# A change to a kernel

A Trainium2 kernel in raw Bass. Each change is traced through the code before it is run; then its result is given, and at the end why.

## The inputs

From the reference program:

~~~python
D_MODEL = 1024
BATCH = 1
SEQ = 256
DEPTH = 2
CHUNK = 64
CONV_W = 512
CONV_K = 31
SGU_W = 512
SGU_GROUPS = 4
SGU_CHUNK = 128
ATTN_HEADS = 8
ATTN_HEAD_DIM = 64
ATTN_W = ATTN_HEADS * ATTN_HEAD_DIM
ATTN_LEFT_CHUNKS = 8
ATTN_BAND = (ATTN_LEFT_CHUNKS + 1) * CHUNK
REL_MIN = -(CHUNK - 1)
REL_MAX = 128
N_REL = REL_MAX - REL_MIN + 1
N_BRANCH = 3
N_IN = 2 * CONV_W + 2 * SGU_W + 3 * ATTN_W + N_BRANCH * D_MODEL
D_FF = 2816
N_EXPERTS = 8
TOP_K = 2
D_FF_EXPERT = 3584
N_DENSE = (DEPTH + 1) // 2
N_MOE = DEPTH // 2
EPS = 1e-6
NEG_INF = -1e30
kernel_name = "hybrid_conv_sgu_chunkattn_moe_trunk"
_drawn_inputs = setup_inputs
def setup_inputs(seed: int = 0) -> dict:
    key = jax.random.key(seed)
    ks = iter(jax.random.split(key, 32))
    def nrm(shape, scale):
        return jax.random.normal(next(ks), shape, jnp.float32) * scale
    L, D = DEPTH, D_MODEL
    return {
        "x": nrm((BATCH, SEQ, D), 1.0),
        "mix_norm_g": 1.0 + nrm((L, D), 0.02),
        "w_in": nrm((L, D, N_IN), D ** -0.5),
        "b_gate": nrm((L, N_BRANCH * D), 0.02),
        "conv_dw_w": nrm((L, CONV_K, CONV_W), CONV_K ** -0.5),
        "conv_dw_b": nrm((L, CONV_W), 0.02),
        "conv_ln_g": 1.0 + nrm((L, CONV_W), 0.02),
        "conv_ln_b": nrm((L, CONV_W), 0.02),
        "conv_out_w": nrm((L, CONV_W, D), CONV_W ** -0.5),
        "sgu_ln_g": 1.0 + nrm((L, SGU_W), 0.02),
        "sgu_ln_b": nrm((L, SGU_W), 0.02),
        "sgu_ws": nrm((L, SGU_GROUPS, SGU_CHUNK, SGU_CHUNK), SGU_CHUNK ** -0.5),
        "sgu_bs": 1.0 + nrm((L, SGU_GROUPS, SGU_CHUNK), 0.02),
        "sgu_out_w": nrm((L, SGU_W, D), SGU_W ** -0.5),
        "attn_rel_bias": nrm((L, ATTN_HEADS, N_REL), 0.1),
        "attn_out_w": nrm((L, ATTN_W, D), ATTN_W ** -0.5),
        "w_out": nrm((L, D, D), D ** -0.5),
        "ffn_norm_g": 1.0 + nrm((L, D), 0.02),
        "ffn_w_gate": nrm((N_DENSE, D, D_FF), D ** -0.5),
        "ffn_w_up": nrm((N_DENSE, D, D_FF), D ** -0.5),
        "ffn_w_down": nrm((N_DENSE, D_FF, D), D_FF ** -0.5),
        "moe_router": nrm((N_MOE, D, N_EXPERTS), D ** -0.5),
        "moe_w_gate": nrm((N_MOE, N_EXPERTS, D, D_FF_EXPERT), D ** -0.5),
        "moe_w_up": nrm((N_MOE, N_EXPERTS, D, D_FF_EXPERT), D ** -0.5),
        "moe_w_down": nrm((N_MOE, N_EXPERTS, D_FF_EXPERT, D), D_FF_EXPERT ** -0.5),
        "final_norm_g": 1.0 + nrm((D,), 0.02),
    }
def setup_inputs(seed=0):
    import zlib
    import numpy as np
    out = dict(_drawn_inputs(seed))
    spreads = {}
    factors = {'b_gate': 4.015, 'attn_rel_bias': 3.887, 'final_norm_g': 2.814}
    for name, (base, spread) in spreads.items():
        noise = np.random.default_rng([zlib.crc32(name.encode()), seed]).standard_normal(out[name].shape)
        drawn = base * np.exp(spread * noise) if base else spread * noise
        out[name] = __import__('jax').numpy.asarray(drawn.astype(out[name].dtype))
    for name, factor in factors.items():
        out[name] = (out[name] * factor).astype(out[name].dtype)
    return out
~~~

## The kernel

This version passes the check below. Parts that the changes do not touch are left out, as marked.

~~~python
from contextlib import ExitStack
import concourse.bass as bass
from concourse import mybir
F32 = mybir.dt.float32
F32R = mybir.dt.float32r
I32 = mybir.dt.int32
U32 = mybir.dt.uint32
ACT = mybir.ActivationFunctionType
ALU = mybir.AluOpType
AX = mybir.AxisListType
P = 128
D, T, L = 1024, 256, 2
KD, NT = D // P, T // P
CW, TAPS, CG = 512, 31, 4
HEADS, HD = 8, 64
CHUNK, N_REL = 64, 192
FT = 2816 // P
NE, FE = 8, 3584
NJ = FE // 512
# ... lines 20 to 22 left out
UNIT = 1024
RAW, SPLIT, AHEAD = 12, 6, 5
MIX_UNITS, FFN_UNITS, MOE_UNITS = 72, 3 * FT, 12 * NJ
MIX_A, FFN_A = 44, 2 * FT
MIX_BASE = [0, MIX_UNITS + FFN_UNITS]
FFN_BASE = MIX_UNITS
MOE_BASE = MIX_BASE[1] + MIX_UNITS
A_BASE = [0, MIX_A + FFN_A]
FFN_A_BASE = MIX_A
# ... lines 32 to 39 stand in the diff
    return constant if turn is None else turn * stride + constant
# ... lines 41 to 57 left out
def trunk(nc, x, w_in, conv_out_w, sgu_out_w, attn_out_w, w_out, ffn_w_gate, ffn_w_up, ffn_w_down,
          moe_router, moe_w_gate, moe_w_up, moe_w_down, params, sgu_ln_g, sgu_ln_b, sgu_wsT, sgu_bs,
          rel_reversed, ffn_norm_g, final_norm_g, out):
    with ExitStack() as ctx:
# ... lines 62 to 65 left out
        raw = sb("raw", [P, RAW, UNIT])
# ... lines 67 to 70 left out
        br_ab = sb("br_ab", [P, 4096], F32R)
        br_c = sb("br_c", [P, 2048], F32R)
        xT_hi = x_hi[:, :].rearrange("p (k t) -> p k t", k=KD)
        xT_lo = x_lo[:, :].rearrange("p (k t) -> p k t", k=KD)
# ... lines 75 to 83 stand in the diff
        fh_lo = br_c[:, 512:1024].rearrange("p (b t) -> p b t", b=2)
        tok_hi = x_hi[:, :].rearrange("p (i d) -> p i d", i=NT)
        tok_lo = x_lo[:, :].rearrange("p (i d) -> p i d", i=NT)
        slot_parts = [quarter(br_ab, 0, KD), quarter(br_ab, 1, KD)]
        ye_hi, ye_lo = br_ab[:, 2048:3072], br_ab[:, 3072:4096]
        eh_hi = br_c[:, 0:512].rearrange("p (k t) -> p k t", k=4)
        eh_lo = br_c[:, 512:1024].rearrange("p (k t) -> p k t", k=4)
        pick = br_c[:, 1024:1280].rearrange("p (i s) -> p i s", i=NT)
        pickT = br_c[:, 1280:1536]
# ... lines 93 to 104 left out
        qT = sb("qT", [P, 4, T])
        kT = sb("kT", [P, 4, T])
        v_att = sb("v_att", [P, NT, ATTN_W := HEADS * HD])
        bias_t = sb("bias_t", [P, HEADS, 2 * P])
        routeT = bias_t[:, :, :]
        probs = sb("probs", [P, 4 * 384])
        S = probs[:, 0:768].rearrange("p (b n) -> p b n", b=2)
# ... lines 112 to 118 stand in the diff
        e_sl, e_h = uT[:, 0:2, :].rearrange("p a t -> p (a t)"), uT[:, 2:4, :].rearrange("p a t -> p (a t)")
        f_sl, f_h = uT[:, 0:2, :], uT[:, 2:4, :]
        g_ffn_b = qT[:, :, :].rearrange("p a t -> p (a t)")
        g_fin_b = kT[:, :, :].rearrange("p a t -> p (a t)")
# ... lines 123 to 125 left out
        par = sb("par", [P, L * C_LAYER])
        par_half = sb("par_half", [P, L * C_LAYER])
# ... lines 128 to 147 left out
        raw_loaded = [sem(f"raw_loaded{n}") for n in range(RAW)]
        hi_made, lo_made, unit_used = sem("hi_made"), sem("lo_made"), sem("unit_used")
        a_read = [sem("bank0_read"), sem("bank1_read")]
# ... lines 151 to 153 left out
        sgu_par, sgu_mask = sem("sgu_par"), sem("sgu_mask")
        rel_in, rel_out, bias_in, bias_ready = (
            sem("rel_in"), sem("rel_out"), sem("bias_in"), sem("bias_ready"))
        bias_turned, bias_read = sem("bias_turned"), sem("bias_read")
# ... lines 158 to 160 left out
        conv_v, conv_p = sem("conv_v"), sem("conv_p")
        tap_made, tap_added = sem("tap_made"), sem("tap_added")
        mean_made, centred, squared, var_made, conv_norm, conv_act, conv_y, conv_hi_s, conv_lo_s = (
            sem("mean_made"), sem("centred"), sem("squared"), sem("var_made"), sem("conv_norm"),
            sem("conv_act"), sem("conv_y"), sem("conv_hi"), sem("conv_lo"))
        vn_ready, mix_made, um_ready, um_hi, um_lo = (
            sem("vn_ready"), sem("mix_made"), sem("um_ready"), sem("um_hi"), sem("um_lo"))
        s_made, s_read, s_max, s_exp, p_ready, pt_made, pt_read, o_made, o_hi, o_lo = (
            sem("s_made"), sem("s_read"), sem("s_max"), sem("s_exp"), sem("p_ready"),
            sem("pt_made"), sem("pt_read"), sem("o_made"), sem("o_hi"), sem("o_lo"))
        mrg_ready, mrg_hi_s, mrg_lo_s = sem("mrg_ready"), sem("mrg_hi"), sem("mrg_lo")
# ... lines 172 to 177 left out
        pick_ready, gathered, slots_a, slots_v = (
            sem("pick_ready"), sem("gathered"), sem("slots_a"), sem("slots_v"))
        pickT_made, pickT_read = sem("pickT_made"), sem("pickT_read")
# ... lines 181 to 187 left out
        def pcol(layer, c, n=1, half=False):
# ... lines 189 to 191 left out
        def _(sp):
            def load(u, view, src, turn=None):
                if u >= RAW:
                    sp.wait_ge(lo_made, at(u - RAW + 1, turn, 12))
                dst = raw[:, u % RAW, :]
                if view > 1:
                    dst = dst.rearrange("p (k n) -> p k n", k=view)
# ... lines 199 to 201 left out
            def load_mix(layer):
# ... lines 203 to 205 left out
                def columns(c):
                    nonlocal u
                    load(u, KD, w[:, :, c:c + P])
                    u += 1
# ... lines 210 to 214 left out
                for c in range(CG):
                    columns(CW + c * P)
                    columns(c * P)
# ... lines 218 to 227 stand in the diff
                        for m in range(2):
                            columns(3584 + (BRANCH_GATE[b] + 2 * pair + m) * P)
# ... lines 230 to 246 left out
            def load_expert(rnd, e):
# ... lines 248 to 251 left out
                def one(view, src):
                    nonlocal u
                    sp.wait_ge(lo_made, at(u - RAW + 1, e, MOE_UNITS))
                    dst = raw[:, u % RAW, :]
# ... lines 256 to 266 left out
                down(NJ - 1)
            load_mix(0)
            load_ffn(0, down=False)
            with sp.Fori(0, 5) as turn:
# ... lines 271 to 273 left out
            load(FFN_BASE + FFN_UNITS - 1, 1, wd[FT - 1])
# ... lines 275 to 292 stand in the diff
                sp.dma_start(o[i], xn_tok[:, i, :]).then_inc(out_stored, 16)
            sp.wait_ge(out_stored, 16 * NT)
        @block.scalar
        def _(act):
            order = Order(act, act_step)
            def split_hi(u, turn=None, stride=12):
                act.wait_ge(raw_loaded[u % RAW], at(16 * (u // RAW + 1), turn, 16 * stride // RAW))
                if u >= SPLIT or turn is not None:
                    act.wait_ge(unit_used, at(u - SPLIT + 1, turn, stride))
                act.activation(whi[:, u % SPLIT, :], raw[:, u % RAW, :], ACT.Copy).then_inc(hi_made, 1)
# ... lines 303 to 315 left out
            def mix(layer):
                base, heads, y0 = MIX_BASE[layer], HEADS * layer, Y_USES * layer
                uses0 = A_BASE[layer] // 2
                def used(u):
                    act.wait_ge(unit_used, base + u + 1)
                def tap(k):
                    if k == 0:
                        act.wait_ge(a_read[1], uses0 + 4)
                    if k >= 3:
                        act.wait_ge(tap_added, (TAPS - 1) * layer + k - 2)
                    for c in (2, 3):
                        dst = tap_prod[:, k % 2, c - 2, :] if k else cacc[:, c, :]
                        act.activation(dst, cin[:, c, k:k + T], ACT.Copy,
                                       scale=pcol(layer, C_CONVW + TAPS * c + k)).then_inc(tap_made, 1)
# ... lines 330 to 336 stand in the diff
                        c = u // 2
                        if c >= 2:
                            act.wait_ge(a_read[1], uses0 + c - 1)
                        used(u)
                        act.activation(sig[:, c % 2, :], bank[0][:, 0:T], ACT.Tanh, scale=0.5)\
                           .then_inc(a_read[0], 1)
                    elif 8 <= u < 12:
                        used(u)
                        act.activation(uT[:, u - 8, :], bank[u % 2][:, 0:T], ACT.Gelu).then_inc(a_read[u % 2], 1)
                    elif u == 15:
                        used(u)
                        for i in range(NT):
# ... lines 349 to 363 stand in the diff
                        act.wait_ge(um_ready, layer + 1)
                        act.activation(sgu_hi, um, ACT.Copy).then_inc(um_hi, 1)
                    for b in range(3):
                        g = u - BRANCH_UNIT[b]
                        if 0 <= g < 12 and g % 3 < 2:
# ... lines 369 to 373 left out
                            act.activation(gate_t[:, yi % 2, m % 2, :], bank[parity][:, 0:T], ACT.Tanh,
                                           scale=0.5, bias=pcol(layer, C_GATEB + BRANCH_GATE[b] + m, half=True))\
                               .then_inc(a_read[parity], 1)
                    for hd in range(HEADS):
                        s = SLOT_OF_HEAD[hd]
# ... lines 379 to 385 left out
                        if u == s + 3:
                            act.wait_ge(pt_made, heads + hd + 1)
# ... lines 388 to 412 stand in the diff
                        pair = (u - BRANCH_UNIT[2]) // 3
                        act.wait_ge(mrg_ready, 4 * layer + pair + 1)
                        act.activation(mrg_hi[:, 2 * pair:2 * pair + 2, :], merged[:, 2 * pair:2 * pair + 2, :],
                                       ACT.Copy, scale=0.5).then_inc(mrg_hi_s, 1)
            def ffn_silu(f, turn=None):
                u = FFN_BASE + (2 + 3 * (f - 1) if f else 0)
                act.wait_ge(unit_used, at(u + 1, turn, 12))
                if f >= 2 or turn is not None:
                    act.wait_ge(a_read[1], at(FFN_A_BASE // 2 + f - 1, turn, 4))
                act.activation(f_sl[:, f % 2, :], bank[0][:, 0:T], ACT.Silu).then_inc(a_read[0], 1)
            def ffn_hi(f, turn=None):
                act.wait_ge(a_read[1], at(FFN_A_BASE // 2 + f + 1, turn, 4))
                if f >= 2 or turn is not None:
                    act.wait_ge(unit_used, at(FFN_BASE + 2 + 3 * (f - 2) + 3, turn, 12))
                act.activation(fh_hi[:, f % 2, :], f_h[:, f % 2, :], ACT.Copy).then_inc(fh_hi_s, 1)
            def ffn_step(f, turn=None):
                u = FFN_BASE + 2 + 3 * (f - 1)
                split_hi(u + AHEAD, turn)
                split_hi(u + 1 + AHEAD, turn)
# ... lines 432 to 441 stand in the diff
                    if j < NJ and q == 3:
                        c = NJ * (NE * rnd) + j
                        act.wait_ge(unit_used, at(u0 + k + 1, e, MOE_UNITS))
                        act.wait_ge(a_read[1], at(MOE_A_USES + c, e, NJ))
                        act.activation(e_sl, bank[0][:, :], ACT.Silu).then_inc(a_read[0], 1)
                    if j == 1 and q == 8:
# ... lines 448 to 456 stand in the diff
            def expert_hi(rnd, e, j):
                act.wait_ge(eh_made, at(NJ * NE * rnd + j + 1, e, NJ))
                act.activation(eh_hi, bank[2][:, :], ACT.Copy).then_inc(eh_hi_s, 1)
            def gather_read(n, e=None, rounds=(0, 2)):
                for r in rounds:
                    act.wait_ge(gathered, at(4 * n + r + 1, e, 4))
                    act.activation(slot_parts[r // 2][:, 0:4, :], bank[3][:, :], ACT.Copy).then_inc(slots_a, 1)
            norm_sums(0)
            for u in range(AHEAD):
                split_hi(u)
# ... lines 467 to 480 left out
            split_hi(FFN_BASE + FFN_UNITS - 1 + AHEAD)
# ... lines 482 to 488 left out
            for k in range(4):
                act.wait_ge(xt_made, 4 * 3 + k + 1)
                act.activation(routeT[:, 2 * k:2 * k + 2, :], bank[4 + k][:, :].rearrange("p (a t) -> p a t", a=2),
# ... lines 492 to 506 stand in the diff
                               accum_out=small[:, i:i + 1]).then_inc(sumsq, 1)
        @block.vector
        def _(dve):
            order = Order(dve, dve_step)
            def split_lo(u, turn=None, stride=12):
                dve.wait_ge(hi_made, at(u + 1, turn, stride))
                dve.tensor_tensor(wlo[:, u % SPLIT, :], raw[:, u % RAW, :], whi[:, u % SPLIT, :],
                                  ALU.subtract).then_inc(lo_made, 1)
# ... lines 515 to 518 left out
            def rsqrt_steps(order, sums, scale, ready=None):
                last = [0, 0]
# ... lines 521 to 580 left out
            def mix(layer):
                base, heads, y0 = MIX_BASE[layer], HEADS * layer, Y_USES * layer
                uses0 = A_BASE[layer] // 2
# ... lines 584 to 600 left out
                taps_done = 0
                for u in range(MIX_UNITS):
                    split_lo(base + u + AHEAD)
                    if u < 8 and u % 2:
                        c = u // 2
                        dve.wait_ge(a_read[0], uses0 + c + 1)
                        used(u)
# ... lines 608 to 614 stand in the diff
                    if u == 15:
# ... lines 616 to 627 left out
                    if u == 18:
                        dve.wait_ge(mix_made, layer + 1)
                        for g in range(4):
                            src = bank[2 + g // 2][:, (g % 2) * T:(g % 2 + 1) * T].rearrange("p (n t) -> p n t", n=2)
                            dst = um[:, g, :].rearrange("p (n t) -> p n t", n=2)
# ... lines 633 to 642 left out
                    for hd in range(HEADS):
                        s, two, par2 = SLOT_OF_HEAD[hd], hd % 2, 2 * (hd % 2)
                        if u == s:
# ... lines 646 to 651 left out
                            dve.scalar_tensor_tensor(S[:, two, 256:384], bank[4][:, 256:384], HD ** -0.5,
                                                     bias_t[:, hd, P:], ALU.mult, ALU.add).then_inc(s_read, 1)
                            dve.wait_ge(s_read, heads + hd + 1)
                            for q, (a, b) in enumerate(((0, 256), (256, 384))):
                                ins = dve.tensor_reduce(small[:, 8 + par2 + q:9 + par2 + q], S[:, two, a:b],
# ... lines 657 to 661 left out
                        if u == s + 1:
                            dve.wait_ge(s_exp, 2 * (heads + hd + 1))
                            order.link(dve.reciprocal(small[:, 16 + par2:18 + par2], small[:, 12 + par2:14 + par2]))
                            for q, (a, b) in enumerate(((0, 256), (256, 384))):
# ... lines 666 to 697 stand in the diff
                    for b in range(3):
                        g = u - BRANCH_UNIT[b]
                        if 0 <= g < 12 and g % 3 == 2:
                            pair, yi = g // 3, 4 * b + g // 3
                            a_uses = uses0 + 10 + 4 * b + pair + 1
                            dve.wait_ge(a_read[0], a_uses)
                            dve.wait_ge(a_read[1], a_uses)
                            used(u)
                            y = bank[2 + yi % 2][:, :].rearrange("p (m t) -> p m t", m=2)
                            dst = merged[:, 2 * pair:2 * pair + 2, :]
                            tmp = dst if b == 0 else mtmp
                            if b == 2 and pair:
                                dve.wait_ge(mrg_ready, 4 * layer + pair)
# ... lines 711 to 728 left out
            def ffn_mul(f, turn=None):
                u = FFN_BASE + (2 + 3 * (f - 1) if f else 0) + 1
                dve.wait_ge(unit_used, at(u + 1, turn, 12))
                dve.wait_ge(a_read[0], at(FFN_A_BASE // 2 + f + 1, turn, 4))
                dve.tensor_tensor(f_h[:, f % 2, :], f_sl[:, f % 2, :], bank[1][:, 0:T], ALU.mult)\
                   .then_inc(a_read[1], 1)
# ... lines 735 to 738 left out
            def ffn_step(f, turn=None):
                u = FFN_BASE + 2 + 3 * (f - 1)
                split_lo(u + AHEAD, turn)
                split_lo(u + 1 + AHEAD, turn)
                ffn_mul(f, turn)
# ... lines 744 to 753 stand in the diff
                                            ALU.is_equal, ALU.mult)
                    ins.then_inc(pick_ready, 1)
            def gather_read(n, e=None, rounds=(1, 3)):
                for r in rounds:
                    dve.wait_ge(gathered, at(4 * n + r + 1, e, 4))
                    dve.tensor_copy(slot_parts[r // 2][:, 4:8, :],
                                    bank[6][:, :].rearrange("p (k s) -> p k s", k=4)).then_inc(slots_v, 1)
            def expert_lo(rnd, e, j):
                dve.wait_ge(eh_hi_s, at(NJ * NE * rnd + j + 1, e, NJ))
                dve.tensor_tensor(eh_lo, bank[2][:, :].rearrange("p (k s) -> p k s", k=4), eh_hi,
                                  ALU.subtract).then_inc(eh_lo_s, 1)
            def spread_add(n, q, e):
                i, half = divmod(q, 2)
                dve.wait_ge(spread, at(4 * n + q + 1, e, 4))
                part = h[:, i, half * 512:(half + 1) * 512]
# ... lines 769 to 778 stand in the diff
                    if j == 1 and q in (0, 1):
                        spread_add(NE * rnd, q + 2, e)
                    if 0 < j < NJ and q == 2:
                        expert_lo(rnd, e, j - 1)
                    if j < NJ and q == 7:
                        c = NJ * NE * rnd + j
# ... lines 785 to 796 stand in the diff
                    dve.tensor_tensor(ye_lo[:, part], bank[4 + n][:, :], ye_hi[:, part], ALU.subtract)\
                       .then_inc(ye_lo_s, 1)
            dve.wait_ge(par_loaded, 16)
            dve.tensor_scalar(par_half[:, :], par[:, :], 0.5, None, ALU.mult).then_inc(par_ready, 1)
            order.mark(dve.memset(cin[:, :, 0:TAPS - 1], 0.0))
            norm_scale(0)
            for u in range(AHEAD):
                split_lo(u)
# ... lines 805 to 855 left out
            order.link(dve.tensor_scalar(small[:, 45:46], small[:, 44:45], float(P), None, ALU.is_gt))
# ... lines 857 to 871 stand in the diff
                dve.wait_ge(last_spread, q + 1)
# ... lines 873 to 876 left out
            last = Order(dve, final_step)
            sums = [small[:, i:i + 1] for i in range(NT)]
            for i in rsqrt_steps(last, sums, 1.0 / D, lambda i: dve.wait_ge(sumsq, 2 * 4 + i + 1)):
# ... lines 880 to 882 left out
        def _(pe):
            def unit(u, view, turn=None, stride=12):
                pe.wait_ge(lo_made, at(u + 1, turn, stride))
# ... lines 886 to 906 left out
            def mix(layer):
                base, heads, y0 = MIX_BASE[layer], HEADS * layer, Y_USES * layer
                uses0 = A_BASE[layer] // 2
# ... lines 910 to 940 left out
                        extras(u + n)
# ... lines 942 to 948 stand in the diff
                    ins.then_inc(unit_used, 1)
# ... lines 950 to 960 left out
                def scores(hd):
# ... lines 962 to 969 stand in the diff
                    pe.matmul(bank[4][:, 256:384], qT[r, i, 0:P], kT[r, i, 0:P], start=True, stop=True)\
# ... lines 971 to 992 left out
                def turn_bias(r):
                    pe.wait_ge(bias_ready, layer + 1)
                    if r >= 2:
                        pe.wait_ge(bias_read, 4 * layer + r - 1)
                    pe.matmul(bank[4 + r % 2][:, :], anti[:, :], bias_t[:, 2 * r:2 * r + 2, :],
                              start=True, stop=True).then_inc(bias_turned, 1)
# ... lines 999 to 1011 stand in the diff
                        if u == SLOT_OF_HEAD[hd]:
# ... lines 1013 to 1019 stand in the diff
# ... lines 1020 to 1061 left out
            def gather(n, e, rounds):
                for r in rounds:
                    pe.wait_ge(pick_ready, at(2 * n + 2, e, 2))
                    if r % 2 == 0 and (n or e is not None or r):
                        pe.wait_ge(slots_a, at(2 * n + r // 2, e, 2))
                    if r % 2 == 1 and (n or e is not None or r > 1):
                        pe.wait_ge(slots_v, at(2 * n + r // 2, e, 2))
                    src, b = (tok_hi, tok_lo)[r // 2], bank[3] if r % 2 == 0 else bank[6]
                    for q in range(4):
                        k = 4 * (r % 2) + q
                        for i in range(NT):
                            ins = pe.matmul(b[:, q * P:(q + 1) * P], src[:, i, k * P:(k + 1) * P],
                                            pick[:, i, :], start=i == 0, stop=i == NT - 1)
                    ins.then_inc(gathered, 1)
            def spread_round(n, q, e=None, done=(spread, spread_read)):
# ... lines 1077 to 1080 left out
                for s, y in enumerate((ye_hi, ye_lo)):
# ... lines 1082 to 1088 stand in the diff
                    u += 1
                    return unit(u - 1, view, e, MOE_UNITS)
                def turn_hidden(j):
                    pe.wait_ge(a_read[1], at(MOE_A_USES + NJ * NE * rnd + j + 1, e, NJ))
# ... lines 1093 to 1095 left out
                def down(j):
                    for k in range(4):
                        w = take(1)
                        if k == 0:
                            pe.wait_ge(eh_lo_s, at(NJ * NE * rnd + j + 1, e, NJ))
                        for n in range(2):
                            c = slice(n * 512, (n + 1) * 512)
# ... lines 1103 to 1110 stand in the diff
                        for q in range(4):
# ... lines 1112 to 1119 left out
                        if j == 0:
                            if b == 0:
                                pe.wait_ge(ye_lo_s, at(2 * NE * rnd + 1, e, 2))
                                pe.wait_ge(pickT_read, at(NE * rnd + 1, e, 1))
                            spread_round(NE * rnd, 2 * b, e)
                            spread_round(NE * rnd, 2 * b + 1, e)
                    if j == 1:
                        pe.wait_ge(spread_read, at(4 * NE * rnd + 4, e, 4))
# ... lines 1128 to 1139 stand in the diff
            mix(0)
# ... lines 1141 to 1144 left out
            with pe.Fori(0, 5) as turn:
                for f in range(2, 6):
                    ffn_step(f, turn)
            ffn_down(FT - 1, FFN_BASE + FFN_UNITS - 1, last=True)
# ... lines 1149 to 1167 left out
            pe.wait_ge(flag_ready, 1)
# ... lines 1169 to 1180 stand in the diff
                experts(1)
# ... lines 1182 to 1184 left out
        def _(pool):
            order = Order(pool, pool_step)
            pool.dma_start(par[:, :], params).then_inc(par_loaded, 16)
# ... lines 1188 to 1204 left out
            def layer_params(layer):
# ... lines 1206 to 1216 left out
                pool.memset(bias_t[64:128, :, 192:256], NEG).then_inc(bias_ready, 1)
                pool.wait_ge(bias_ready, layer + 1)
            def conv_taps(layer):
                for k in range(1, TAPS):
                    pool.wait_ge(tap_made, 2 * (TAPS * layer + k + 1))
                    if k > 1:
                        pool.wait_ge(tap_added, (TAPS - 1) * layer + k - 1)
                    pool.tensor_tensor(cacc[:, 2:4, :], cacc[:, 2:4, :], tap_prod[:, k % 2, :, :], ALU.add)\
                        .then_inc(tap_added, 1)
                pool.wait_ge(tap_added, (TAPS - 1) * (layer + 1))
                pool.wait_ge(par_loaded, 16)
# ... lines 1228 to 1240 stand in the diff
            order.mark(pool.iota(iota_i[:, :], [[1, P]], base=0, channel_multiplier=0))
# ... lines 1242 to 1246 left out
def kernel(**inputs):
# ... lines 1248 to 1252 left out
    def columns(v):
        return v.reshape(-1, P).T
    par = []
    for layer in range(L):
# ... lines 1257 to 1281 left out
~~~

## The check

Each version is built for the chip and then run in the instruction-level simulator with its race detector on. The run must end, and the outputs must be finite and agree with the reference within bounds. A version can fail by a data race, a semaphore race, a deadlock, NaN or inf, wrong values, a read of memory that it has not written, or a refusal by the build. The simulator fills memory that was never written with NaN and refuses most reads of bytes that still belong to an earlier tile.

## Change 1, to the kernel above

~~~diff
--- before.py
+++ after.py
@@ -32,8 +32,9 @@
 MOE_A_USES = (A_BASE[1] + MIX_A) // 2
 Y_USES = 9
 BRANCH_UNIT = [28, 40, 52]
-BRANCH_GATE = [8, 0, 16]
-SLOT_OF_HEAD = [28 + 2 * h for h in range(HEADS)]
+BRANCH_GATE = [8, 16, 0]
+SLOT_OF_HEAD = [21 + 2 * h for h in range(HEADS)]
+OUT_OF_HEAD = [max(28, 21 + 2 * h + 6 - h % 2) for h in range(HEADS)]
 C_MIXG, C_GATEB, C_CONVW, C_CONVB, C_LNG, C_LNB, C_FFNG = 0, 8, 32, 156, 160, 164, 168
 C_LAYER = 176
 def at(constant, turn, stride):
@@ -75,9 +76,9 @@
         def quarter(a, n, k):
             return a[:, n * 1024:(n + 1) * 1024].rearrange("p (k t) -> p k t", k=k)
         sgu_hi, sgu_lo = quarter(br_ab, 0, 4), quarter(br_ab, 1, 4)
-        conv_hi, conv_lo = quarter(br_ab, 2, 4), quarter(br_ab, 3, 4)
-        attn_hi, attn_lo = quarter(br_c, 0, 4), quarter(br_c, 1, 4)
-        branch_parts = [(sgu_hi, sgu_lo), (conv_hi, conv_lo), (attn_hi, attn_lo)]
+        attn_hi, attn_lo = quarter(br_ab, 2, 4), quarter(br_ab, 3, 4)
+        conv_hi, conv_lo = quarter(br_c, 0, 4), quarter(br_c, 1, 4)
+        branch_parts = [(sgu_hi, sgu_lo), (attn_hi, attn_lo), (conv_hi, conv_lo)]
         mrg_hi = br_ab[:, 0:2048].rearrange("p (k t) -> p k t", k=KD)
         mrg_lo = br_ab[:, 2048:4096].rearrange("p (k t) -> p k t", k=KD)
         fh_hi = br_c[:, 0:512].rearrange("p (b t) -> p b t", b=2)
@@ -112,7 +113,7 @@
         pT = probs[:, 768:1536].rearrange("p (b n) -> p b n", b=2)
         ln_gb = probs[:, 0:1024].rearrange("p (b n) -> p b n", b=2)
         stat = sb("stat", [P, 4, T])
-        sig, mtmp = stat[:, 0:2, :], stat[:, 0:2, :]
+        sig, mtmp = stat[:, 0:2, :], qT[:, 0:2, :]
         tap_prod = stat[:, :, :].rearrange("p (b c) t -> p b c t", b=2)
         bs_b = sb("bs_b", [P, 4, P])
         wsT = sb("wsT", [P, 4, P])
@@ -218,10 +219,11 @@
                 for c in range(4):
                     columns(1024 + c * P)
                 rows(1536)
-                for c in range(8):
+                for c in range(4):
                     columns(2048 + c * P)
+                    columns(2560 + c * P)
                 rows(3072)
-                outs = [sgu_out_w, conv_out_w, attn_out_w]
+                outs = [sgu_out_w, attn_out_w, conv_out_w]
                 for b in range(3):
                     wo = outs[b][layer].rearrange("(k p) n -> p k n", p=P)
                     for pair in range(4):
@@ -275,18 +277,11 @@
             load_mix(1)
             with sp.Fori(0, NE) as e:
                 load_expert(0, e)
-            def no_units(rnd):
-                for u in range(MOE_BASE + MOE_UNITS * NE * rnd, MOE_BASE + MOE_UNITS * NE * rnd + AHEAD):
-                    sp.wait_ge(lo_made, u - RAW + 1)
-                    sp.dma_start(raw[0:1, u % RAW, 0:P], params[0:1, 0:P]).then_inc(raw_loaded[u % RAW], 16)
             sp.wait_ge(flag_ready, 1)
             again = sp.value_load(flag[0:1, 0:1], min_val=0, max_val=1)
             with sp.If(again > 0):
                 with sp.Fori(0, NE) as e:
                     load_expert(1, e)
-                no_units(2)
-            with sp.If(again < 1):
-                no_units(1)
             o = out.rearrange("b (i p) d -> (b i) p d", p=P)
             for i in range(NT):
                 sp.wait_ge(out_ready, i + 1)
@@ -330,7 +325,7 @@
                 taps_done = 0
                 for u in range(MIX_UNITS):
                     split_hi(base + u + AHEAD)
-                    while u >= 8 and taps_done < min(TAPS, 2 + (u - 8) * 4 // 3):
+                    while u >= 8 and taps_done < min(TAPS, u - 7):
                         tap(taps_done)
                         taps_done += 1
                     if u < 8 and u % 2 == 0:
@@ -349,15 +344,15 @@
                             act.activation(v_tok[:, i, :], bank[2 + i][:, :], ACT.Gelu).then_inc(y_read[i], 1)
                     elif 16 <= u < 24:
                         used(u)
-                        dst = (qT if u < 20 else kT)[:, u % 4, :]
+                        dst = (kT if u % 2 else qT)[:, (u - 16) // 2, :]
                         act.activation(dst, bank[u % 2][:, 0:T], ACT.Copy).then_inc(a_read[u % 2], 1)
                     elif u == 27:
                         used(u)
                         for i in range(NT):
                             act.activation(v_att[:, i, :], bank[2 + i][:, :], ACT.Copy).then_inc(y_read[i], 1)
-                    if 20 <= u < 24:
-                        act.wait_ge(bias_turned, 4 * layer + u - 19)
-                        act.activation(bias_t[:, 2 * (u - 20):2 * (u - 20) + 2, :],
+                    if 16 <= u < 20:
+                        act.wait_ge(bias_turned, 4 * layer + u - 15)
+                        act.activation(bias_t[:, 2 * (u - 16):2 * (u - 16) + 2, :],
                                        bank[4 + u % 2][:, :].rearrange("p (a t) -> p a t", a=2),
                                        ACT.Copy).then_inc(bias_read, 1)
                     if u == 19:
@@ -388,25 +383,25 @@
                             if hd >= 2:
                                 act.wait_ge(o_made, heads + hd - 1)
                             act.activation(pT[:, hd % 2, :], bank[6][:, 0:384], ACT.Copy).then_inc(pt_read, 1)
-                        if u == s + 5 and hd % 2:
+                        if u == OUT_OF_HEAD[hd] and hd % 2:
                             act.wait_ge(o_made, heads + hd + 1)
                             act.activation(attn_hi[:, hd // 2, :], bank[7][:, 0:T], ACT.Copy).then_inc(o_hi, 1)
-                    if u == 33:
+                    if u == 43:
                         act.wait_ge(centred, layer + 1)
                         act.activation(csq, cacc[:, :, :], ACT.Square).then_inc(squared, 1)
-                    if u == 37:
+                    if u == 46:
                         act.wait_ge(conv_norm, layer + 1)
                         for c in range(CG):
                             order.mark(act.activation(csq[:, c, :], cacc[:, c, :], ACT.Tanh,
                                                       scale=pcol(layer, C_LNG + c, half=True),
                                                       bias=pcol(layer, C_LNB + c, half=True)))
-                    if u == 38:
+                    if u == 47:
                         act.wait_ge(act_step, order.value())
                         for c in range(CG):
                             act.activation(cacc[:, c, :], cacc[:, c, :], ACT.Identity,
                                            scale=pcol(layer, C_LNG + c), bias=pcol(layer, C_LNB + c))\
                                .then_inc(conv_act, 1)
-                    if u == 40:
+                    if u == 49:
                         act.wait_ge(conv_y, layer + 1)
                         act.activation(conv_hi, cacc[:, :, :], ACT.Copy, scale=0.5).then_inc(conv_hi_s, 1)
                     if u >= BRANCH_UNIT[2] and (u - BRANCH_UNIT[2]) % 3 == 2 and u < 64:
@@ -432,10 +427,11 @@
                 ffn_silu(f, turn)
                 split_hi(u + 2 + AHEAD, turn)
                 ffn_hi(f, turn)
-            def expert(rnd, e):
+            def expert(rnd, e, last=False):
                 u0 = MOE_BASE + MOE_UNITS * NE * rnd
                 for k in range(MOE_UNITS):
-                    split_hi(u0 + k + AHEAD, e, MOE_UNITS)
+                    if not last or k + AHEAD < MOE_UNITS:
+                        split_hi(u0 + k + AHEAD, e, MOE_UNITS)
                     j, q = (0, k) if k < 8 else ((k - 8) // 12 + 1, (k - 8) % 12)
                     if j < NJ and q == 1 and j:
                         expert_hi(rnd, e, j - 1)
@@ -448,9 +444,11 @@
                         act.wait_ge(pickT_made, at(NE * rnd + 1, e, 1))
                         act.activation(pickT, bank[7][:, 0:T], ACT.Copy).then_inc(pickT_read, 1)
                     if j == NJ - 1 and q == 7:
-                        gather_read(9 * rnd + 1, e, (0,))
+                        if not last:
+                            gather_read(NE * rnd + 1, e, (0,))
                         expert_hi(rnd, e, NJ - 1)
-                        gather_read(9 * rnd + 1, e, (2,))
+                        if not last:
+                            gather_read(NE * rnd + 1, e, (2,))
                 act.wait_ge(unit_used, at(u0 + MOE_UNITS, e, MOE_UNITS))
                 for n in range(2):
                     act.activation(ye_hi[:, n * 512:(n + 1) * 512], bank[4 + n][:, :], ACT.Copy).then_inc(ye_hi_s, 1)
@@ -492,15 +490,18 @@
                                ACT.Copy).then_inc(route_read, 1)
             act.wait_ge(gap_ready, 2)
             act.activation(small[:, 24:26], small[:, 20:22], ACT.Exp).then_inc(gap_exp, 1)
-            gather_read(0)
-            with act.Fori(0, NE) as e:
-                expert(0, e)
+            def experts(rnd):
+                gather_read(NE * rnd)
+                with act.Fori(0, NE - 1) as e:
+                    expert(rnd, e)
+                expert(rnd, NE - 1, last=True)
+            experts(0)
             act.wait_ge(flag_ready, 1)
             again = act.value_load(flag[0:1, 0:1], min_val=0, max_val=1)
             with act.If(again > 0):
-                gather_read(9)
-                with act.Fori(0, NE) as e:
-                    expert(1, e)
+                for u in range(AHEAD):
+                    split_hi(MOE_BASE + MOE_UNITS * NE + u)
+                experts(1)
             for i in range(NT):
                 act.wait_ge(last_spread_read, 2 * i + 2)
                 act.activation(xn_tok[:, i, :], h[:, i, :], ACT.Square,
@@ -608,7 +609,7 @@
                         dve.scalar_tensor_tensor(cin[:, c, TAPS - 1:], sig[:, c % 2, :], 1.0, bank[1][:, 0:T],
                                                  ALU.add, ALU.mult).then_inc(a_read[1], 1)
                     if u >= 4 and taps_done < 2 * (TAPS + 1):
-                        pace = 0 if u == 15 else 1 if 12 <= u <= 18 else 3
+                        pace = 0 if u == 15 else 3 if u < 12 else 1 if u <= 18 else 2
                         for _ in range(min(pace, 2 * (TAPS + 1) - taps_done)):
                             tap(taps_done)
                             taps_done += 1
@@ -666,32 +667,32 @@
                                 dve.tensor_scalar(S[:, two, a:b], S[:, two, a:b],
                                                   small[:, 16 + par2 + q:17 + par2 + q], None, ALU.mult)\
                                    .then_inc(p_ready, 1)
-                        if u == s + 5 and two:
+                        if u == OUT_OF_HEAD[hd] and two:
                             dve.wait_ge(o_hi, (heads + hd + 1) // 2)
                             dve.tensor_tensor(attn_lo[:, hd // 2, :], bank[7][:, 0:T], attn_hi[:, hd // 2, :],
                                               ALU.subtract).then_inc(o_lo, 1)
-                    if u == 32:
+                    if u == 42:
                         dve.wait_ge(mean_made, layer + 1)
                         dve.tensor_tensor(cacc[:, :, :], cacc[:, :, :],
                                           bank[5][:, 0:T].unsqueeze(1).to_broadcast([P, CG, T]),
                                           ALU.subtract).then_inc(centred, 1)
-                    if u == 34:
+                    if u == 44:
                         dve.wait_ge(var_made, layer + 1)
                         v_st, y_st, t_st = stat[:, 0, :], stat[:, 1, :], stat[:, 2, :]
                         order.link(dve.tensor_scalar(v_st, bank[5][:, T:2 * T], EPS, None, ALU.add))
                         order.link(dve.tensor_scalar(y_st.bitcast(I32), v_st.bitcast(I32), -0.5, RSQRT_SEED,
                                                      ALU.mult, ALU.add))
                         newton(v_st, y_st, t_st)
-                    if u == 36:
+                    if u == 45:
                         newton(v_st, y_st, t_st)
                         newton(v_st, y_st, t_st)
                         dve.tensor_tensor(cacc[:, :, :], cacc[:, :, :],
                                           stat[:, 1:2, :].to_broadcast([P, CG, T]), ALU.mult).then_inc(conv_norm, 1)
-                    if u == 39:
+                    if u == 48:
                         dve.wait_ge(conv_act, CG * (layer + 1))
                         dve.scalar_tensor_tensor(cacc[:, :, :], csq, 1.0, cacc[:, :, :], ALU.add, ALU.mult)\
                            .then_inc(conv_y, 1)
-                    if u == 40:
+                    if u == 50:
                         dve.wait_ge(conv_hi_s, layer + 1)
                         dve.scalar_tensor_tensor(conv_lo, cacc[:, :, :], 0.5, conv_hi, ALU.mult, ALU.subtract)\
                            .then_inc(conv_lo_s, 1)
@@ -744,10 +745,8 @@
                 split_lo(u + 2 + AHEAD, turn)
                 ffn_lo(f, turn)
             def build_pick(n, e=None):
-                if e is not None:
-                    dve.wait_ge(pickT_made, at(n - n // 9, e, 1))
-                elif n == 0:
-                    dve.wait_ge(pickT_read, 1)
+                if n:
+                    dve.wait_ge(pickT_made, at(n, e, 1))
                 for i in range(NT):
                     c = bass.ds(at(0 if e is None else 1, e, 1), 1)
                     ins = dve.tensor_scalar(pick[:, i, :], iota, slot[:, i, c], chosen[:, i, c],
@@ -769,10 +768,11 @@
                 c = bass.ds(at(0, e, 1), 1)
                 dve.scalar_tensor_tensor(part, bank[6 + q % 2][:, :], weight[:, i, c], part,
                                          ALU.mult, ALU.add).then_inc(spread_read, 1)
-            def expert(rnd, e):
+            def expert(rnd, e, last=False):
                 u0 = MOE_BASE + MOE_UNITS * NE * rnd
                 for k in range(MOE_UNITS):
-                    split_lo(u0 + k + AHEAD, e, MOE_UNITS)
+                    if not last or k + AHEAD < MOE_UNITS:
+                        split_lo(u0 + k + AHEAD, e, MOE_UNITS)
                     j, q = (0, k) if k < 8 else ((k - 8) // 12 + 1, (k - 8) % 12)
                     if j == 0 and q in (4, 5):
                         spread_add(NE * rnd, q - 4, e)
@@ -785,12 +785,14 @@
                         dve.wait_ge(unit_used, at(u0 + k + 1, e, MOE_UNITS))
                         dve.wait_ge(a_read[0], at(MOE_A_USES + c + 1, e, NJ))
                         dve.tensor_tensor(e_h, e_sl, bank[1][:, :], ALU.mult).then_inc(a_read[1], 1)
-                    if j == 2 and q == 0:
-                        build_pick(9 * rnd + 1, e)
+                    if j == 2 and q == 0 and not last:
+                        build_pick(NE * rnd + 1, e)
                     if j == NJ - 1 and q == 7:
-                        gather_read(9 * rnd + 1, e, (1,))
+                        if not last:
+                            gather_read(NE * rnd + 1, e, (1,))
                         expert_lo(rnd, e, NJ - 1)
-                        gather_read(9 * rnd + 1, e, (3,))
+                        if not last:
+                            gather_read(NE * rnd + 1, e, (3,))
                 for n in range(2):
                     dve.wait_ge(ye_hi_s, at(2 * NE * rnd + n + 1, e, 2))
                     part = slice(n * 512, (n + 1) * 512)
@@ -857,15 +859,18 @@
             dve.tensor_copy(flag[:, :], small[:, 45:46]).then_inc(flag_ready, 1)
             def experts(rnd):
                 order.link(dve.tensor_scalar(slot[:, :, :], rank[:, :, :], float(-P * rnd), None, ALU.add))
-                build_pick(9 * rnd)
-                gather_read(9 * rnd)
-                with dve.Fori(0, NE) as e:
+                build_pick(NE * rnd)
+                gather_read(NE * rnd)
+                with dve.Fori(0, NE - 1) as e:
                     expert(rnd, e)
+                expert(rnd, NE - 1, last=True)
             experts(0)
             dve.wait_ge(flag_ready, 1)
             again = dve.value_load(flag[0:1, 0:1], min_val=0, max_val=1)
             with dve.If(again > 0):
                 order.link(dve.tensor_copy(weight[:, :, 0:1], weight[:, :, NE:NE + 1]))
+                for u in range(AHEAD):
+                    split_lo(MOE_BASE + MOE_UNITS * NE + u)
                 experts(1)
             for q in range(4):
                 i, half = divmod(q, 2)
@@ -942,7 +947,7 @@
                 def y_unit(u, b, pair):
                     yi = 4 * b + pair
                     w = unit(base + u, 4)
-                    pe.wait_ge([um_lo, conv_lo_s, o_lo][b], [layer + 1, layer + 1, 4 * layer + 4][b])
+                    pe.wait_ge([um_lo, o_lo, conv_lo_s][b], [layer + 1, 4 * layer + 4, layer + 1][b])
                     pe.wait_ge(y_read[yi % 2], y0 + 3 + yi // 2)
                     for m in range(2):
                         ins = turned(bank[2 + yi % 2][:, m * T:(m + 1) * T], w, m * P, branch_parts[b], 4)
@@ -962,8 +967,9 @@
                     r, i = slice(64 * (hd % 2), 64 * (hd % 2) + 64), hd // 2
                     if hd == 0:
                         pe.wait_ge(bias_read, 4 * (layer + 1))
-                        pe.wait_ge(a_read[0], uses0 + 10)
-                        pe.wait_ge(a_read[1], uses0 + 10)
+                    if r.start == 0:
+                        pe.wait_ge(a_read[0], uses0 + 7 + i)
+                        pe.wait_ge(a_read[1], uses0 + 7 + i)
                     if heads + hd:
                         pe.wait_ge(s_read, heads + hd)
                     pe.matmul(bank[4][:, 0:256], qT[r, i, P:T], kT[r, i, :], start=True, stop=True)
@@ -999,13 +1005,13 @@
                 def extras(u):
                     if u == 18:
                         sgu_mix()
-                    if 20 <= u < 24:
-                        turn_bias(u - 20)
-                    if u == 32:
+                    if 16 <= u < 20:
+                        turn_bias(u - 16)
+                    if u == 42:
                         pe.wait_ge(conv_v, 2 * (layer + 1))
                         pe.wait_ge(conv_p, 2 * (layer + 1))
                         channel_mean(cacc, 0).then_inc(mean_made, 1)
-                    if u == 34:
+                    if u == 44:
                         pe.wait_ge(squared, layer + 1)
                         channel_mean(csq, T).then_inc(var_made, 1)
                     for hd in range(HEADS):
@@ -1013,7 +1019,7 @@
                             scores(hd)
                         if u == SLOT_OF_HEAD[hd] + 3:
                             turn_p(hd)
-                        if u == SLOT_OF_HEAD[hd] + 6 - hd % 2:
+                        if u == OUT_OF_HEAD[hd]:
                             head_out(hd)
                 for u in range(12):
                     a_unit(u)
@@ -1082,7 +1088,7 @@
                     ins = pe.matmul(bank[6 + q % 2][:, :], pickT[:, i * P:(i + 1) * P], y[:, c],
                                     start=s == 0, stop=s == 1)
                 ins.then_inc(done[0], 1)
-            def expert(rnd, e):
+            def expert(rnd, e, last=False):
                 u = MOE_BASE + MOE_UNITS * NE * rnd
                 def take(view):
                     nonlocal u
@@ -1103,8 +1109,8 @@
                             ins = product(bank[4 + n][:, :], [eh_hi[:, k, :], eh_lo[:, k, :]],
                                           [w[0][:, 0, c], w[1][:, 0, c]], j == 0 and k == 0, j == NJ - 1 and k == 3)
                         ins.then_inc(unit_used, 1)
-                pe.wait_ge(slots_a, at(2 * (9 * rnd) + 2, e, 2))
-                pe.wait_ge(slots_v, at(2 * (9 * rnd) + 2, e, 2))
+                pe.wait_ge(slots_a, at(2 * NE * rnd + 2, e, 2))
+                pe.wait_ge(slots_v, at(2 * NE * rnd + 2, e, 2))
                 for j in range(NJ):
                     for b in range(2):
                         pe.wait_ge(a_read[b], at(MOE_A_USES + NJ * NE * rnd + j, e, NJ))
@@ -1128,12 +1134,13 @@
                         for i in range(NT):
                             ins = pe.transpose(bank[7][:, i * P:(i + 1) * P], pick[:, i, :].bitcast(F32), ident[:, :])
                         ins.then_inc(pickT_made, 1)
-                    if j == NJ - 1:
-                        gather(9 * rnd + 1, e, (0, 1))
+                    if j == NJ - 1 and not last:
+                        gather(NE * rnd + 1, e, (0, 1))
                     if j:
                         down(j - 1)
                 turn_hidden(NJ - 1)
-                gather(9 * rnd + 1, e, (2, 3))
+                if not last:
+                    gather(NE * rnd + 1, e, (2, 3))
                 down(NJ - 1)
             pe.wait_ge(consts, 3)
             norm_turn(0)
@@ -1169,12 +1176,12 @@
             def experts(rnd):
                 if rnd:
                     pe.wait_ge(spread_read, 4 * NE * rnd)
-                gather(9 * rnd, None, range(4))
-                with pe.Fori(0, NE) as e:
+                gather(NE * rnd, None, range(4))
+                with pe.Fori(0, NE - 1) as e:
                     expert(rnd, e)
+                expert(rnd, NE - 1, last=True)
                 pe.wait_ge(ye_lo_s, 2 * NE * (rnd + 1) + 1)
                 pe.wait_ge(pickT_read, NE * (rnd + 1) + 1)
-                pe.wait_ge(slots_v, 2 * 9 * (rnd + 1))
             experts(0)
             again = pe.value_load(flag[0:1, 0:1], min_val=0, max_val=1)
             with pe.If(again > 0):
@@ -1228,13 +1235,14 @@
                 for c in (2, 3):
                     pool.tensor_scalar(cacc[:, c, :], cacc[:, c, :], 0.5, pcol(layer, C_CONVB + c),
                                        ALU.mult, ALU.add).then_inc(conv_p, 1)
+                pool.wait_ge(conv_p, 2 * (layer + 1))
             layer_params(0)
             conv_taps(0)
             pool.wait_ge(um_lo, 1)
             pool.wait_ge(o_lo, 4)
             layer_params(1)
             conv_taps(1)
-            pool.wait_ge(o_lo, 4 * L)
+            pool.wait_ge(mrg_ready, 4 * L)
             pool.dma_start(g_ffn_b, ffn_norm_g[1:2, :].partition_broadcast(P)).then_inc(wide_loaded, 16)
             pool.dma_start(g_fin_b, final_norm_g.unsqueeze(0).partition_broadcast(P)).then_inc(wide_loaded, 16)
             pool.dma_start(router, moe_router[0].rearrange("(k p) e -> p k e", p=P)).then_inc(router_in, 16)
~~~

### Trace

1. The hunks in order.
 - `BRANCH_GATE`, `SLOT_OF_HEAD`, `OUT_OF_HEAD`: branches become sgu, attention, conv; heads start at unit 21; head outputs get their own table.
 - Views: attn parts move to `br_ab` 2048:4096, conv parts to `br_c`; `mtmp` moves from `stat` to `qT[:, 0:2, :]`.
 - SP: q and k columns alternate, `outs` reordered, `no_units` removed.
 - ACT mix: slower taps, q/k destinations, bias copies at 16–19 (banks 4, 5), conv steps at 43–49.
 - ACT experts: a `last` form, seven looped trips plus one unrolled, gather index `NE*rnd`, a refill of AHEAD units before round 1.
 - DVE: tap pace, conv steps at 42–50, `build_pick` waits, the same `last` form and refill.
 - PE: `y_unit` waits, `scores` waits, `extras` units, gather counts, one `slots_v` wait dropped.
 - Pool: a `conv_p` wait; `mrg_ready` replaces `o_lo` before the `qT`/`kT` loads.

2. Branch pairing. Gates become 8, 16, 0; `outs` becomes sgu, attn, conv; `branch_parts` and the waits `[um_lo, o_lo, conv_lo_s]` follow the same order, with counts layer+1, 4·layer+4, layer+1. All four lists agree.

3. q/k order. SP loads unit 16 = q0, 17 = k0, up to 23 = k3. ACT writes `(kT if u % 2 else qT)[:, (u - 16) // 2, :]`, so unit 21 goes to kT[2]. Bank u%2 is unchanged. Are the score waits large enough? Each bank has 4 reads from units 0–7 and 2 from 8–11, so units 16 and 17 make both counts uses0+7. Head pair i needs 7+i. Head 6 (i=3, slot 33) waits for 10, which is units 22 and 23. An odd head uses its even partner's wait, earlier on the PE queue. Closed.

4. Bias turning at 16–19. `turn_bias(r)` writes bank 4+r%2; ACT reads bank 4+u%2 with r=u-16, the same parity. r=2 waits for `bias_read` 1 and r=3 for 2, given by ACT at 16 and 17. At 18 the PE runs `sgu_mix` on banks 2 and 3 first; its `v_tok` input comes from units 12–15 and DVE steps at 15, none needing unit 18's bias. `scores(0)` waits for all four `bias_read`. No cycle appears, and bank 4 is free.

5. Head pipeline. Slots are 21, 23, …, 35; `OUT_OF_HEAD` is 28, 28, 31, 32, 35, 36, 39, 40. At 28 the PE loop runs `head_out(0)`, `head_out(1)`, then `turn_p(2)`. ACT at 28 waits for `o_made` 2 to copy pair 0, then for `pt_made` 3; the PE meets both in that order. The pT copy of head 2 waits for `o_made` 1. Head 7 finishes at 40, so `o_lo` reaches 4 before `y_unit` at 42 needs it. Closed for deadlock.

6. Is `v_att` ready for `head_out(0)`? ACT copies it at 27. Before, pT of head 0 was copied at 31, later on ACT than `v_att`. Now it is copied at 24 and head 1's at 26, so `pt_read` no longer implies `v_att`. A direct `y_read` wait in `head_out` would close this; those lines (within 971–992) are left out. The printed code neither shows nor excludes the wait. The floor of 28 in `OUT_OF_HEAD` places the call after the v units. This stays open.

7. Conv chain and taps. ACT makes tap u-8 at unit u, so tap 30 comes at 38. DVE needs 64 steps: 24 by unit 11, 3 at 12–14, 3 at 16–18, and the other 34 at two each from 19 to 35. PE at 42 waits for `conv_v` and `conv_p`, both complete by then. The chain runs mean PE 42, `centred` DVE 42, `squared` ACT 43, `var_made` PE 44, DVE 44–45, ACT 46–47, DVE 48, ACT 49, DVE 50; `conv_lo_s` is needed at 54. Does ACT 43 need something after PE 44? `split_hi(48)` needs unit 42 used, and gate 43 needs unit 43. No cycle.

8. New storage. `mtmp` in qT: the first write is DVE at 42 after `used(42)`; the last score read of qT is at 35, and by the Trainium skill's page TensorE: Matmul & The Clock Gate, matmuls complete in program order. Layer 1 writes qT from ACT, which had waited for each `mrg_ready` of layer 0. The load of `g_ffn_b` into qT now waits for `mrg_ready` 8 instead of `o_lo` 8, covering layer 1's use.
 `stat` is free at 44: `mean_made` follows `conv_p`, which follows all tap additions.
 `mrg_lo` overlays attn parts: its first write follows y unit 54, and attention's last read is unit 51. `mrg_hi` overlays sgu parts, last read at 39. conv in `br_c` is last read at 63, before the FFN or expert parts reuse it.

9. Pool reload for layer 1. `o_lo` 4 now arrives near 40 while conv is still normalising. The visible targets are `bias_t`, and `ln_gb` in probs; head 7 has been read by then. The loads in lines 1206–1211 are left out. csq was used at 33–39 alongside S and pT before, so it was not in probs.

10. Expert counts. Before, nine gathers per round; now one at entry plus seven, n = 0..7, then 8..15. `pick_ready` gains 2 per build: n=8 waits for 18, the ninth build. `slots_a` and `slots_v` gain 2 per gather; expert 7 waits for 2+14 = 16, and round 1 e=0 waits for 18. `pickT_made` is 8 per round: `build_pick(8)` waits for 8, and its looped form with n=9, e=0 waits for 9. For the unrolled trip e is the integer 7, and `at` returns constant + 7·stride.

11. Split pipeline. MOE_BASE is 210. The last expert skips k ≥ 79, so hi and lo end at 882. Round 1 splits 882..886 first; `unit_used` need for 882 is 877, already met, and SP loads those units inside its own If. Without round 1 no unit waits for data, so `no_units` has no consumer. Units 84 long preserve slots modulo 12 and 6.

12. Dropped `slots_v` wait after the round: bank 6 was last written for gather 7, whose reads expert 7 waits for at entry, and its spread reads are waited for at j=1. Bank 7 is held by `pickT_read`. Closed.

13. Dropped `pickT_read` 1 before `build_pick(0)`: pick is `br_c` 1024:1280 and pickT 1280:1536, disjoint. The initial increment is in a left-out line, so an initial fill wider than pickT cannot be ruled out; PE still waits for `pickT_read` before using pickT.

14. Forecast: the printed waits and counts agree throughout. The riskiest new access is the `v_att` read at unit 28, whose own wait would be in left-out lines; a missing one would be a data race, possible rather than shown. The riskiest visible one, `mtmp` in qT, is closed by `used(u)` and `pool.wait_ge(mrg_ready, 4 * L)`. A pass is the likelier result.

Verdict before the run: it passes the check (chance of passing: 70 in 100).

### Result

The version passed the check.

## Why change 1 passed

A near version failed with a data race:

~~~text
RaceCondition: Serialization hazard (Pool instruction with Q7 core 4 writing SBUF partitions 64-79 then Pool instruction with Q7 core 0 writing SBUF partitions 64-79): the earlier instruction is Pool instruction #58 and engine Pool is only synchronized with Pool instructions through #56 when the current instruction issues; two Q7 cores both reading, or both writing, the same 16 SBUF partitions at the same time can corrupt data and hang the Pool engine (seen on trn2 hardware). Make the Pool engine wait for the earlier instruction's completion before it issues the current one.
Earlier instruction:
[cut]
~~~

From that version to this one:

~~~diff
--- before.py
+++ after.py
@@ -1236,4 +1236,5 @@
                     pool.tensor_scalar(cacc[:, c, :], cacc[:, c, :], 0.5, pcol(layer, C_CONVB + c),
                                        ALU.mult, ALU.add).then_inc(conv_p, 1)
+                pool.wait_ge(conv_p, 2 * (layer + 1))
             layer_params(0)
             conv_taps(0)
~~~

The easiest place to break was Pool's step from `conv_taps(0)` to `layer_params(1)`. The last instructions of `conv_taps` are `tensor_scalar` on `cacc[:, c, :]`, starting at partition 0, so core 4 writes partitions 64-79. `layer_params` does `pool.memset(bias_t[64:128, :, 192:256], NEG)`, starting at 64, so core 0 writes 64-79. The reported pair is likely the last `tensor_scalar` and `pool.memset(wsT[64:128, :, 0:64], 0.0)`, which `layer_params` issues before the `bias_t` memset and which also starts at 64; the cut message names neither. The near version leaves the earlier one, #58, unwaited (synchronized only through #56); `pool.wait_ge(conv_p, 2 * (layer + 1))` waits for both.

In the kernel before the change `o_lo` 4 did this indirectly. Its last increment came at unit 47 (42+5) on DVE, after unit 32's `dve.wait_ge(mean_made, layer + 1)`, and PE's `mean_made` follows `pe.wait_ge(conv_p, 2 * (layer + 1))`. Now `o_lo` 4 falls at unit 40 and the mean at 42, so it no longer implies `conv_p`.

The deciding rule is the message's: two cores may not write the same 16 partitions at once. The Trainium skill's GPSIMD Engine Reference adds that consecutive Pool instructions are no barrier between cores. At the end of layer 1, `mrg_ready` 8 comes after the conv chain.

On a chip. No chip run of this version is shown, and a pass in the simulator leaves that open.

The trace in hindsight. The forecast was right, but no step closed the real risk. Step 1 listed "a `conv_p` wait" and nothing followed it. Step 9 saw that `o_lo` 4 now comes earlier, but checked only which buffers the reload hits, not what Pool itself still had running. Step 9 is false in "while conv is still normalising": `o_lo` reaches 4 at DVE unit 40, and the first centring is issued at unit 42. Steps 6, 9 and 13 rested partly on left-out lines. The pass settles their doubts for the simulator: no race on `v_att`, the layer 1 reload, or the first `pick` build was reported. Step 12 is false in "bank 6 was last written for gather 7": expert 7's own spread rounds at j = 0 write `bank[6 + q % 2]` after that gather. The `spread_read` wait at j = 1, which the step also names, covers them, so its conclusion stands. The other counts recomputed hold: 34 tap steps from 19 to 35, `pick_ready` 18, units 882 to 886.

To carry over. When a change moves the producer of a semaphore that Pool waits on, list which earlier Pool instructions that wait covered through other engines, and check Pool neighbours whose operands start at different partitions (here 0, then 64) for a wait on the earlier one's completion.
